# A change to a kernel

A Trainium2 kernel in Tile. Each change is traced through the code before it is run; then its result is given, and at the end why.

## The inputs

From the reference program:

~~~python
D_MODEL = 1024
BATCH = 1
SEQ = 1024
DEPTH = 1
PLE_DIM = 256
POOL_GROUPS = 4
POOL_WIDTH = D_MODEL // 2
POOL_GROUP_DIM = POOL_WIDTH // POOL_GROUPS
POOL_WINDOWS = (2, 4, 8, 16)
MAX_WINDOW = 16
LRU_WIDTH = D_MODEL
LRU_HEADS = 8
LRU_HEAD_DIM = LRU_WIDTH // LRU_HEADS
CONV_WIDTH = 4
LRU_C = 8.0
N_BRANCHES = 2
D_FF = ((8 * D_MODEL // 3 + 255) // 256) * 256
RMS_EPS = 1e-6
IN_COLS = POOL_WIDTH + 2 * LRU_WIDTH + N_BRANCHES * D_MODEL
kernel_name = "hybrid_pool_rglru_gated_block"
_drawn_inputs = setup_inputs
def setup_inputs(seed: int = 0) -> dict:
    key = jax.random.key(seed)
    ks = jax.random.split(key, 32)
    f32 = jnp.float32
    nrm = lambda k, shape, fan_in: jax.random.normal(k, shape, f32) * (fan_in ** -0.5)
    gain = lambda k, shape: 1.0 + 0.02 * jax.random.normal(k, shape, f32)
    small = lambda k, shape: 0.02 * jax.random.normal(k, shape, f32)
    u = jax.random.uniform(ks[14], (DEPTH, LRU_WIDTH), f32, 0.9, 0.999)
    s = u ** (1.0 / LRU_C)
    lru_lambda = jnp.log(s) - jnp.log1p(-s)
    return {
        "x": jax.random.normal(ks[0], (BATCH, SEQ, D_MODEL), f32),
        "p": jax.random.normal(ks[1], (DEPTH, BATCH, SEQ, PLE_DIM), f32),
        "norm1_g": gain(ks[2], (DEPTH, D_MODEL)),
        "w_in": nrm(ks[3], (DEPTH, D_MODEL, IN_COLS), D_MODEL),
        "b_gate": small(ks[4], (DEPTH, N_BRANCHES, D_MODEL)),
        "pool_w": nrm(ks[5], (DEPTH, POOL_GROUPS, POOL_GROUP_DIM, POOL_GROUP_DIM), POOL_GROUP_DIM),
        "pool_scale": 1.0 + 0.1 * jax.random.normal(ks[6], (DEPTH, POOL_WIDTH), f32),
        "pool_proj": nrm(ks[7], (DEPTH, POOL_WIDTH, D_MODEL), POOL_WIDTH),
        "conv_w": nrm(ks[8], (DEPTH, CONV_WIDTH, LRU_WIDTH), CONV_WIDTH),
        "conv_b": small(ks[9], (DEPTH, LRU_WIDTH)),
        "w_rg": nrm(ks[10], (DEPTH, LRU_HEADS, LRU_HEAD_DIM, LRU_HEAD_DIM), LRU_HEAD_DIM),
        "b_rg": small(ks[11], (DEPTH, LRU_HEADS, LRU_HEAD_DIM)),
        "w_ig": nrm(ks[12], (DEPTH, LRU_HEADS, LRU_HEAD_DIM, LRU_HEAD_DIM), LRU_HEAD_DIM),
        "b_ig": small(ks[13], (DEPTH, LRU_HEADS, LRU_HEAD_DIM)),
        "lru_lambda": lru_lambda,
        "lru_proj": nrm(ks[15], (DEPTH, LRU_WIDTH, D_MODEL), LRU_WIDTH),
        "w_out": nrm(ks[16], (DEPTH, D_MODEL, D_MODEL), D_MODEL),
        "norm2_g": gain(ks[17], (DEPTH, D_MODEL)),
        "w_ffn_in": nrm(ks[18], (DEPTH, D_MODEL, 2 * D_FF), D_MODEL),
        "w_ffn_out": nrm(ks[19], (DEPTH, D_FF, D_MODEL), D_FF),
        "ple_norm_g": gain(ks[20], (DEPTH, D_MODEL)),
        "w_ple_gate": nrm(ks[21], (DEPTH, D_MODEL, D_MODEL), D_MODEL),
        "w_ple_proj": nrm(ks[22], (DEPTH, PLE_DIM, D_MODEL), PLE_DIM),
        "final_g": gain(ks[23], (D_MODEL,)),
    }
def setup_inputs(seed=0):
    import zlib
    import numpy as np
    out = dict(_drawn_inputs(seed))
    spreads = {}
    factors = {'norm1_g': 5.045,
     'b_gate': 8.0,
     'b_rg': 8.0,
     'b_ig': 8.0,
     'norm2_g': 4.582,
     'ple_norm_g': 8.0,
     'final_g': 2.904}
    for name, (base, spread) in spreads.items():
        noise = np.random.default_rng([zlib.crc32(name.encode()), seed]).standard_normal(out[name].shape)
        drawn = base * np.exp(spread * noise) if base else spread * noise
        out[name] = __import__('jax').numpy.asarray(drawn.astype(out[name].dtype))
    for name, factor in factors.items():
        out[name] = (out[name] * factor).astype(out[name].dtype)
    return out
~~~

## The kernel

This version passes the check below. Parts that the changes do not touch are left out, as marked.

~~~python
from collections import deque
from contextlib import ExitStack
import concourse.bass as bass
import concourse.tile as tile
from concourse import mybir
from concourse._compat import with_exitstack
F32 = mybir.dt.float32
BF16 = mybir.dt.bfloat16
F32R = mybir.dt.float32r
AF = mybir.ActivationFunctionType
ALU = mybir.AluOpType
ET = mybir.EngineType
P = 128
D = 1024
T = 1024
H = 512
KD = D // P
DFF = 2816
NJ = DFF // P
PLE = 256
KP = PLE // P
NG = 4
NH = 8
EPS = 1e-6
LRU_C = 8.0
# ... lines 26 to 34 stand in the diff
PRODUCT = {1: ("A11", "B11", "A"), 2: ("A12", "B21", "B"), 3: ("S4", "B22", "C"),
           4: ("A22", "T4", "A"), 5: ("S1", "T1", "C"), 6: ("S2", "T2", "A"), 7: ("S3", "T3", "A")}
# ... lines 37 to 42 stand in the diff
    nc = tc.nc
    act, dve, pool, pe = nc.scalar, nc.vector, nc.gpsimd, nc.tensor
    cp = ctx.enter_context(tc.tile_pool(name="cp", bufs=1))
    ap_ = ctx.enter_context(tc.tile_pool(name="ap", bufs=1))
    dp = ctx.enter_context(tc.tile_pool(name="dp", bufs=1, space=bass.MemoryType.DRAM))
    pp = ctx.enter_context(tc.tile_pool(name="pp", bufs=8, space=bass.MemoryType.PSUM))
    ctx.enter_context(tc.manual_schedule(engines={ET.PE, ET.SP, ET.DVE, ET.Activation, ET.Pool}))
    def at(name, dt=F32):
        return ap_.tile([P, T], dt, name=name, tag="a", bufs=NA)
    def ps():
        return pp.tile([P, H], F32, name="ps", tag="ps")
    def spill(name):
        return dp.tile([P, T], F32, name=name, tag=name)
    LOW, HIGH = slice(0, H), slice(H, T)
# ... lines 57 to 59 left out
    for _ in range(NWARM):
# ... lines 61 to 71 left out
    def col(base, i):
        return cv[:, base + i:base + i + 1]
    def hi(op, x):
        act.copy(op[:, :x.shape[1]], x)
    def lo(op, x):
        n = x.shape[1]
        dve.tensor_tensor(op[:, H:H + n], x, op[:, :n].bitcast(F32), ALU.subtract)
    def split(x, name):
        ops = at(name, F32R), at(name, F32R)
        for op, s in zip(ops, (LOW, HIGH)):
            hi(op, x[:, s])
        for op, s in zip(ops, (LOW, HIGH)):
            lo(op, x[:, s])
        return ops
    def split_scaled(x, scale, name):
        ops = at(name, F32R), at(name, F32R)
        for op, s in zip(ops, (LOW, HIGH)):
            act.activation(op[:, :H], x[:, s], AF.Copy, scale=scale)
        for op, s in zip(ops, (LOW, HIGH)):
            dve.scalar_tensor_tensor(op[:, H:], x[:, s], scale, op[:, :H].bitcast(F32), ALU.mult,
                                     ALU.subtract)
        return ops
    class Raw:
        def __init__(self, src):
            self.src, self.tile = src, None
        def load(self):
            if self.tile is None:
                n = self.src.shape[-1]
                self.tile = at("wr")
                nc.sync.dma_start(self.tile[:, :n], self.src)
    class Direct:
        def __init__(self, raw, a, b):
            self.raw, self.a, self.b = raw, a, b
        def load(self):
            self.raw.load()
        def first(self):
            self.x = self.raw.tile[:, self.a:self.b]
            self.op = at("w", F32R)
            hi(self.op, self.x)
        def second(self):
            lo(self.op, self.x)
            del self.x
# ... lines 114 to 129 stand in the diff
                dve.tensor_sub(s2, s1, a11)
                return s2
            if "s34" not in self.s:
# ... lines 133 to 142 stand in the diff
        def load(self):
            if self.name in ("A11", "A12"):
                self.pair.r1.load()
            else:
                self.pair.r2.load()
        def first(self):
            self.x = self.pair.sum_of(self.name)
            self.op = at("w", F32R)
            hi(self.op, self.x)
        def second(self):
            lo(self.op, self.x)
            del self.x
    def mm3(bank, wop, c, xop, first, last, more=False):
        a, b = wop[:, c * P:(c + 1) * P], wop[:, H + c * P:H + (c + 1) * P]
        pe.matmul(bank, a, xop[:, :H], start=first, stop=False, skip_group_check=more)
        pe.matmul(bank, a, xop[:, H:], start=False, stop=False, skip_group_check=more)
        pe.matmul(bank, b, xop[:, :H], start=False, stop=last, skip_group_check=more)
    def mm6(banks, wop, c, xops, first, last):
        a, b = wop[:, c * P:(c + 1) * P], wop[:, H + c * P:H + (c + 1) * P]
        for w, s, f, e in ((a, LOW, first, False), (a, HIGH, False, False), (b, LOW, False, last)):
# ... lines 163 to 181 stand in the diff
    units = []
    inserted = deque()
    def drive():
        wseq, place = [], {}
        for u in units:
            for w in u.wops:
                if id(w) not in place:
                    place[id(w)] = len(wseq)
                    wseq.append(w)
        loaded = made = done = 0
        at_w = 0
        before = None
        def after():
# ... lines 195 to 238 stand in the diff
        else:
            sq = at("sq")
            act.activation(sq, x, AF.Square)
            dve.tensor_add(ss, ss, sq)
    class Rstd:
        def __init__(self, ss, t0=0, t1=T):
            self.ss, self.t0, self.t1, self.n = ss, t0, t1, (t1 - t0) // P
        def sums(self, last=None):
            n = self.n
            m = ps()
            for i in range(n):
                t = self.t0 + i * P
# ... lines 251 to 263 left out
        def spread(self, r=None, keep=True):
            r = self.r if r is None else r
            rep = at("rstd") if keep else None
            for b in range(0, self.n, 4):
                bank = ps()
                n = min(4, self.n - b)
                for i in range(n):
                    pe.matmul(bank[:, i * P:(i + 1) * P],
                              r[:, b + i:b + i + 1].broadcast_to([P, P]), ident, start=True, stop=True)
                if not keep:
                    return bank
                act.copy(rep[:, self.t0 + b * P:self.t0 + (b + n) * P], bank[:, :n * P])
            return rep
    class Acts:
        def __init__(self):
            self.op = {}
            self.a, self.b, self.t12 = {}, {}, {}
        def put(self, k, name, x):
            op = at("x" + name, F32R)
            hi(op, x)
            self.op[name, k] = op
            return op, x
        def top(self, k, x):
# ... lines 287 to 322 stand in the diff
        def unit(i, q):
            wname, xname, bname = PRODUCT[q]
            w = Sum(ws[i], wname)
            def emit():
                if (i, bname) not in banks:
# ... lines 328 to 335 stand in the diff
                    outs[i] = out_of(i)
                outs[i](q, banks[i, bname])
# ... lines 338 to 347 stand in the diff
    class Plain:
        def __init__(self, then1, then2):
            self.then = then1, then2
            self.z, self.left = None, {2, 3}
        def __call__(self, q, bank):
            if self.z is None:
                self.z = at("z"), at("z")
            self.left.discard(q)
            z1, z2 = self.z
            if q == 1:
                act.copy(z1[:, LOW], bank)
            elif q == 2:
                dve.tensor_add(z1[:, LOW], z1[:, LOW], bank)
            elif q == 6:
                act.copy(z1[:, HIGH], bank)
            elif q == 3:
                dve.tensor_add(z1[:, HIGH], z1[:, HIGH], bank)
            elif q == 5:
                act.copy(z2[:, HIGH], bank)
            elif q == 7:
                dve.tensor_add(z2[:, HIGH], z2[:, HIGH], bank)
            else:
                act.copy(z2[:, LOW], bank)
                self.then[1](z2)
            if q in (2, 3) and not self.left:
# ... lines 373 to 426 stand in the diff
                xa.top(k, xk[k])
            elif name == "B21":
                normed(xk[4 + k], col(C_G1, 4 + k))
                xa.bottom(k, xk[4 + k])
        xa.make(name)
    sc = cp.tile([P, 8, NH], F32, name="sc")
    e_, d_, s_, s2, acc, mx, nsp, psp = (sc[:, i, :] for i in range(8))
    def softplus():
        lam = cv[:, C_LAM:C_LAM + NH]
# ... lines 436 to 442 stand in the diff
        pool.tensor_scalar(acc, s2, 1.0 / 17, 1.0 / 15, ALU.mult, ALU.add)
        for q in (13, 11, 9, 7, 5, 3, 1):
            pool.tensor_mul(acc, acc, s2)
            pool.tensor_scalar(acc, acc, 1.0 / q, None, ALU.add)
        pool.tensor_mul(acc, acc, s_)
        pool.tensor_scalar(mx, lam, -1.0, 0.0, ALU.mult, ALU.max)
        pool.tensor_add(acc, acc, acc)
        pool.tensor_add(acc, acc, mx)
        pool.tensor_scalar(nsp, acc, -LRU_C, None, ALU.mult)
        pool.tensor_scalar(psp, acc, LRU_C, None, ALU.mult)
        yield 0.4
    gl_spill = [spill(f"gl{c}") for c in range(NH)]
    y_spill = [spill(f"y{c}") for c in range(NH)]
    g_spill = [spill(f"g{i}") for i in range(16)]
    m_spill = [spill(f"mx{i}") for i in range(NG)]
    def chain(c, z):
        wr = at("wrg")
# ... lines 460 to 466 stand in the diff
                                     ALU.mult, ALU.add)
            yield 1.3
        w = at("wrgo", F32R)
        xo = at("xc0", F32R), at("xc1", F32R)
# ... lines 471 to 481 stand in the diff
            def emit():
                banks.extend((ps(), ps()))
                for i in (0, 1):
                    mm3(banks[i], w, i, xo[h], True, True)
            def post():
                s = (LOW, HIGH)[h]
                act.activation(r[:, s], banks[0], AF.Sigmoid, bias=col(C_BR, c))
                act.activation(ig[:, s], banks[1], AF.Sigmoid, bias=col(C_BI, c))
# ... lines 490 to 516 stand in the diff
        yield 2.3
        dve.tensor_mul(ig, ig, gl)
        yield 1.2
        nc.sync.dma_start(y_spill[c], ig)
        have.add(("y", c))
    wpo = {}
    def pooling(gi, z):
        w = 2 << gi
        wr = at("wrp")
        nc.sync.dma_start(wr[:, :P], w_pool[:, gi * P:(gi + 1) * P])
        cur = z
        for i in range(gi + 1):
            d = 1 << i
            nxt = at("ws")
            pool.tensor_copy(nxt[:, :d], cur[:, :d])
            dve.tensor_add(nxt[:, d:], cur[:, d:], cur[:, :T - d])
            cur = nxt
            yield 1.3
        dve.tensor_mul(cur[:, :w], cur[:, :w], icnt[:, :w])
        dve.tensor_sub(cur[:, :w], cur[:, :w], z[:, :w])
        dve.scalar_tensor_tensor(cur[:, w:], cur[:, w:], 1.0 / w, z[:, w:], ALU.mult, ALU.subtract)
        yield 1.6
        wo = at("wpo", F32R)
        xo = at("pl0", F32R), at("pl1", F32R)
# ... lines 541 to 547 stand in the diff
        yield 1.6
        banks = []
        mx_ = at("mx")
        def emit():
            banks.extend((ps(), ps()))
            mm6(banks, wo, 0, xo, True, True)
        def post():
            for b, s in zip(banks, (LOW, HIGH)):
                act.activation(mx_[:, s], b, AF.Copy, scale=col(C_PS, gi))
            nc.sync.dma_start(m_spill[gi], mx_)
            have.add(("mx", gi))
        inserted.append(Unit([], emit, post))
        yield 0.5
    ZP, ZL, ZG, ZS = 0, 4, 12, 20
# ... lines 562 to 567 stand in the diff
            act.activation(z, z, AF.Gelu_apprx_tanh)
            nc.sync.dma_start(gl_spill[i - ZG], z)
            have.add(("gl", i - ZG))
        def gate(z):
            act.activation(z, z, AF.Sigmoid, bias=col(C_BG, i - ZS))
            nc.sync.dma_start(g_spill[i - ZS], z)
        return gate if i >= ZS else gelu if i >= ZG else lru if i >= ZL else pool_
    zs = []
    rest = [(ZP, ZP + 1), (ZP + 2, ZP + 3)] + [(ZS + i, ZS + i + 1) for i in range(0, 16, 2)]
    for c in range(0, NH, 2):
        zs += [(ZL + c, ZL + c + 1), (ZG + c, ZG + c + 1)] + rest[:2]
        rest = rest[2:]
    zs += rest
    background.append(softplus())
    strassen(xa, [(w_in[a], w_in[b]) for a, b in zs],
             lambda i: Plain(then(zs[i][0]), then(zs[i][1])), pre_z)
    def plain(srcs, nk, xs_of, done, pre=None, cols=0):
        for m, src in enumerate(srcs):
            raws = Raw(src)
            banks = {}
            parts = [(a, min(a + 4, nk)) for a in range(0, nk, 4)]
            for a, b in parts:
                w = Direct(raws, a * P, b * P)
                def emit(m=m, w=w, a=a, b=b, banks=banks):
                    if a == 0:
                        banks[m] = ps(), ps()
                    xs = xs_of()
                    for k in range(a, b):
                        mm6(banks[m], w.op, k - a, xs[k], k == 0, k == nk - 1)
                def post(m=m, b=b, banks=banks):
                    if b == nk:
                        done(m, banks[m])
                def before(m=m, a=a):
                    if pre is not None:
                        pre(m, a)
                units.append(Unit([w], emit, post, before, us=1.36 * (b - a)))
    mixed, ys = {}, {}
    t0 = {}
    gate_of = {}
    def load_gate(i):
        gate_of[i] = at("g")
        nc.sync.dma_start(gate_of[i], g_spill[i])
# ... lines 610 to 637 stand in the diff
            load_gate(m + 1)
    def done_pproj(m, banks):
        g = gate_of.pop(m)
        for b, s in zip(banks, (LOW, HIGH)):
            dve.tensor_mul(g[:, s], g[:, s], b)
        t0[m] = g
    plain([w_pproj[m] for m in range(KD)], NG, lambda: mixed, done_pproj, pre_pproj)
# ... lines 645 to 653 stand in the diff
        g = gate_of.pop(8 + m)
        for b, s in zip(banks, (LOW, HIGH)):
            dve.tensor_mul(g[:, s], g[:, s], b)
        dve.tensor_add(g, g, t0.pop(m))
        ms[m] = split(g, "m")
    plain([w_lru[m] for m in range(KD)], KD, lambda: ys, done_lru, pre_lru)
    h_spill = [spill(f"h{m}") for m in range(KD)]
    va = Acts()
    xr = {}
    def load_xr(m):
        xr[m] = at("xr")
# ... lines 665 to 689 left out
    plain([w_out[m] for m in range(KD)], KD, lambda: ms, done_out, pre_out)
    f_spill = [spill(f"f{j}") for j in range(NJ)]
    def pre_fin(name):
        if name == "B11":
            if "pre" in state:
                return
            state["pre"] = True
        elif name != "T1":
            va.make(name)
        if name == "B21":
            state["norm2"].sums()
            n2 = state["norm2"]
            ratio = cp.tile([P, 8], F32, name="ratio")
            dve.reciprocal(ratio, norm1.r)
            dve.tensor_mul(ratio, ratio, n2.r)
            state["ratio"] = ratio
        if name == "T2":
# ... lines 707 to 713 stand in the diff
            g, u = self.g, self.u
            if q == 1:
                act.copy(g[:, LOW], bank)
            elif q == 2:
                dve.tensor_add(g[:, LOW], g[:, LOW], bank)
            elif q == 6:
                act.copy(g[:, HIGH], bank)
            elif q == 3:
                dve.tensor_add(g[:, HIGH], g[:, HIGH], bank)
            elif q == 5:
                act.copy(u[:, HIGH], bank)
            elif q == 7:
# ... lines 726 to 778 stand in the diff
        nc.sync.dma_start(es[m], e_spill[m])
    def ple_gate(m, s, bank, ss, last=False):
        hm = hs[m][:, s]
        g = state["gp"] = at("pg")
        g = g[:, :H]
        dve.tensor_mul(g, bank, state["rstd3"][:, s])
# ... lines 785 to 823 left out
    plain([w_pg[m] for m in range(KD - NHOLD)], KD, lambda: v2, done_pg, pre_pg)
# ... lines 825 to 829 left out
    for p, s in enumerate((LOW, HIGH)):
        for m in range(KD - NHOLD, KD):
            bank = []
            def emit(p=p, m=m, bank=bank):
                bank.append(ps())
                for k in range(KD):
                    if p == 1 and m == KD - NHOLD and k == 5:
                        halves[0] = Rstd(state["ss4"], 0, H)
                        halves[0].sums()
                    mm3(bank[0], tails[m][k // 4].op, k % 4, v2[k][p], k == 0, k == KD - 1)
                if p == 1 and m == KD - NHOLD:
                    rep = halves[0].spread(keep=False)
                    todo.extend((rep, i, LOW) for i in range(KD))
            def post(p=p, m=m, s=s, bank=bank):
                end = p == 1 and m == KD - 1
# ... lines 845 to 852 left out
                rep = n4.spread(keep=False)
                for i in range(KD):
                    store(rep, i, HIGH)
            def pre(p=p, m=m):
# ... lines 857 to 860 left out
def kernel(**inputs):
# ... lines 862 to 865 left out
    def cols(v):
        return v.reshape(-1, P).T
    def tiles(w):
        k, m = w.shape
        return np.ascontiguousarray(
            w.reshape(k // P, P, m // P, P).transpose(2, 1, 0, 3)).reshape(m // P, P, k)
    vec = np.concatenate([
        cols(a["norm1_g"][0]), cols(a["b_gate"][0].reshape(-1)), cols(a["pool_scale"][0]),
# ... lines 874 to 879 stand in the diff
        "vec": vec,
        "w_in": tiles(a["w_in"][0]),
        "w_rgig": np.concatenate([a["w_rg"][0], a["w_ig"][0]], axis=2),
        "w_pool": a["pool_w"][0].transpose(1, 0, 2).reshape(P, NG * P),
        "w_pproj": tiles(a["pool_proj"][0]),
# ... lines 885 to 891 stand in the diff
    arrays = {k: np.ascontiguousarray(v) for k, v in arrays.items()}
    nc = bacc.Bacc("TRN2", target_bir_lowering=False, num_devices=1)
    args = [nc.dram_tensor(k, v.shape, F32, kind="ExternalInput").ap() for k, v in arrays.items()]
    args.append(nc.dram_tensor("outT", (KD, P, T), F32, kind="ExternalOutput").ap())
# ... lines 896 to 899 left out
    return np.ascontiguousarray(got.reshape(D, T).T).reshape(1, T, D)
~~~

## The check

Each version is built for the chip and then run in the instruction-level simulator with its race detector on. The run must end, and the outputs must be finite and agree with the reference within bounds. A version can fail by a data race, a semaphore race, a deadlock, NaN or inf, wrong values, a read of memory that it has not written, or a refusal by the build. The simulator fills memory that was never written with NaN and refuses most reads of bytes that still belong to an earlier tile. Tile gives a tile its slot at its first write; tiles of one tag take their slots in the order in which the code first writes them, while other ready work may be reordered; a deadlock over slots is found when the kernel is built. The race detector takes semaphore waits and drains, with what follows from them, as order. Queue order serves between TensorE's matmuls and transposes, except in the row-tile case below; on another engine it does not order a compute instruction's write after an earlier compute instruction's read, whatever the distance. It also counts as data races, when nothing orders them, two engines on one PSUM bank and 32-partition quadrant, reads included; two matmuls from different row tiles of one tiling mode into one bank and quadrant; and two Pool instructions in which different Q7 cores both read or both write the same 16 partitions, the cores being counted from each operand's start partition. A wait on an engine's compute instruction covers its earlier compute instructions. Most reads of SBUF or PSUM bytes last written under another tensor's name are refused, padding included.

## Change 1, to the kernel above

~~~diff
--- before.py
+++ after.py
@@ -26,9 +26,10 @@
 NA = 51
 NWARM = 10
 NHOLD = 4
-CHUNKS = ((0, 8), (8, 16), (16, 22))
+CHUNKS = ((0, 4), (4, 8), (8, 11))
 AHEAD = 2
 LOADS = 5
+RATE = 0.5
 C_G1, C_BG, C_PS, C_CW, C_CB, C_BR, C_BI, C_LAM, C_G2, C_G3, C_GF = (
     0, 8, 24, 28, 60, 68, 76, 84, 92, 100, 108)
 NCONST = 116
@@ -37,6 +38,7 @@
 class Unit:
     def __init__(self, wops, emit, post=None, pre=None, us=2.7):
         self.wops, self.emit, self.post, self.pre, self.us = wops, emit, post, pre, us
+        self.ahead, self.loads = AHEAD, LOADS
 @with_exitstack
 def hybrid_block(ctx: ExitStack, tc: tile.TileContext, xT, pT, vec, w_in, w_rgig, w_pool,
                  w_pproj, w_lru, w_out, w_fin, w_fout, w_pg, w_pp, outT):
@@ -114,16 +116,19 @@
     class PairOf:
         def __init__(self, src1, src2):
             self.r1, self.r2, self.s = Raw(src1), Raw(src2), {}
+            self.n = src1.shape[-1] // 2
         def sum_of(self, name):
-            a11, a12 = self.r1.tile[:, LOW], self.r1.tile[:, HIGH]
-            a21, a22 = self.r2.tile[:, LOW], self.r2.tile[:, HIGH]
+            n = self.n
+            low, high = slice(0, n), slice(H, H + n)
+            a11, a12 = self.r1.tile[:, :n], self.r1.tile[:, n:2 * n]
+            a21, a22 = self.r2.tile[:, :n], self.r2.tile[:, n:2 * n]
             if name[0] == "A":
                 return {"A11": a11, "A12": a12, "A21": a21, "A22": a22}[name]
             if name in ("S1", "S2"):
                 if "s12" not in self.s:
                     self.s["s12"] = at("s12")
                 t = self.s["s12"]
-                s1, s2 = t[:, LOW], t[:, HIGH]
+                s1, s2 = t[:, low], t[:, high]
                 if name == "S1":
                     dve.tensor_add(s1, a21, a22)
                     return s1
@@ -133,10 +138,10 @@
                 self.s["s34"] = at("s34")
             t = self.s["s34"]
             if name == "S3":
-                dve.tensor_sub(t[:, LOW], a11, a21)
-                return t[:, LOW]
-            dve.tensor_sub(t[:, HIGH], a12, self.s["s12"][:, HIGH])
-            return t[:, HIGH]
+                dve.tensor_sub(t[:, low], a11, a21)
+                return t[:, low]
+            dve.tensor_sub(t[:, high], a12, self.s["s12"][:, high])
+            return t[:, high]
     class Sum:
         def __init__(self, pair, name):
             self.pair, self.name = pair, name
@@ -163,19 +168,37 @@
             for bank, xop in zip(banks, xops):
                 pe.matmul(bank, w, xop[:, s], start=f, stop=e)
     background = deque()
+    have = set()
     credit = [0.0]
+    def step(g):
+        try:
+            return next(g)
+        except StopIteration:
+            background.remove(g)
+            return 0.0
     def run_background(us):
-        credit[0] = min(credit[0] + us, 4.0)
-        while background and credit[0] > 0:
-            g = background[0]
-            try:
-                cost = next(g)
-            except StopIteration:
-                background.popleft()
-                continue
-            credit[0] -= cost
-            if len(background) > 1:
-                background[0], background[1] = background[1], background[0]
+        credit[0] = min(credit[0] + us, 3.0)
+        waiting = []
+        while credit[0] > 0:
+            g = next((g for g in list(background)[:3] if g not in waiting), None)
+            if g is None:
+                return
+            cost = step(g)
+            if cost is None:
+                waiting.append(g)
+            else:
+                credit[0] -= cost
+                if g in background and len(background) > 1 and background[0] is g:
+                    background[0], background[1] = background[1], background[0]
+    def force(*keys):
+        while any(k not in have for k in keys):
+            assert background or inserted, keys
+            for g in list(background)[:3]:
+                step(g)
+            while inserted:
+                u = inserted.popleft()
+                u.emit()
+                u.post()
     def finish(g):
         for _ in g:
             pass
@@ -195,44 +218,32 @@
             if before is not None and before.post is not None:
                 before.post()
         for u in units:
-            while True:
-                extra = inserted.popleft() if inserted else None
-                if extra is None:
-                    break
+            while inserted:
                 after()
-                before = extra
-                extra.emit()
-                run_background(0.5)
+                before = inserted.popleft()
+                before.emit()
             after()
             before = u
             for w in u.wops:
                 at_w = max(at_w, place[id(w)])
-            ahead = getattr(u, "ahead", AHEAD)
-            while loaded < len(wseq) and loaded <= at_w + ahead + 1 + LOADS:
+            last = min(at_w + u.ahead, len(wseq) - 1)
+            while loaded < len(wseq) and loaded <= last + 1 + u.loads:
                 wseq[loaded].load()
                 loaded += 1
-            while done < len(wseq) and done <= at_w + ahead:
-                if made <= done:
-                    wseq[made].first()
-                    made += 1
+            while done < made and done <= last:
                 wseq[done].second()
                 done += 1
-                if made < len(wseq) and made <= at_w + ahead + 1:
-                    wseq[made].first()
-                    made += 1
+            while made < len(wseq) and made <= last + 1:
+                wseq[made].first()
+                made += 1
+            while done <= at_w:
+                wseq[done].second()
+                done += 1
             if u.pre is not None:
                 u.pre()
-            run_background(u.us * 0.42)
+            run_background(u.us * RATE)
             u.emit()
         after()
-    def need(key):
-        while key not in have:
-            g = background[0]
-            try:
-                next(g)
-            except StopIteration:
-                background.popleft()
-    have = set()
     def add_square(x, ss, first):
         if first:
             act.activation(ss, x, AF.Square)
@@ -287,36 +298,38 @@
             self.a[k] = x
         def bottom(self, k, x):
             self.b[k] = x
+        def source(self, k, name):
+            a, b = self.a.get(k), self.b.get(k)
+            if name == "B11":
+                return a[:, LOW]
+            if name == "B21":
+                return b[:, LOW]
+            if name == "B22":
+                return b[:, HIGH]
+            if name == "T1":
+                self.t12[k] = at("t12")
+                x = self.t12[k][:, LOW]
+                dve.tensor_sub(x, a[:, HIGH], a[:, LOW])
+            elif name == "T2":
+                x = self.t12[k][:, HIGH]
+                dve.tensor_sub(x, b[:, HIGH], self.t12[k][:, LOW])
+            elif name == "T3":
+                x = a[:, HIGH]
+                dve.tensor_sub(x, b[:, HIGH], x)
+            else:
+                x = b[:, LOW]
+                dve.tensor_sub(x, x, self.t12[k][:, HIGH])
+            return x
         def make(self, name):
             before = None
             for k in range(4):
-                a, b = self.a.get(k), self.b.get(k)
-                if name == "B11":
-                    x = a[:, LOW]
-                elif name == "T1":
-                    self.t12[k] = at("t12")
-                    x = self.t12[k][:, LOW]
-                    dve.tensor_sub(x, a[:, HIGH], a[:, LOW])
-                elif name == "B21":
-                    x = b[:, LOW]
-                elif name == "T2":
-                    x = self.t12[k][:, HIGH]
-                    dve.tensor_sub(x, b[:, HIGH], self.t12[k][:, LOW])
-                elif name == "B22":
-                    x = b[:, HIGH]
-                elif name == "T3":
-                    x = a[:, HIGH]
-                    dve.tensor_sub(x, b[:, HIGH], x)
-                else:
-                    x = b[:, LOW]
-                    dve.tensor_sub(x, x, self.t12[k][:, HIGH])
-                now = self.put(k, name, x)
+                now = self.put(k, name, self.source(k, name))
                 if before is not None:
                     lo(*before)
                 before = now
             lo(*before)
     ORDER = ("B11", "T1", "B21", "T2", "B22", "T3", "T4")
-    def strassen(acts, pairs, out_of, pre=None):
+    def strassen(acts, pairs, out_of, pre=None, nk=4):
         ws = [PairOf(*p) for p in pairs]
         banks = {}
         outs = {}
@@ -328,8 +341,8 @@
                     banks[i, bname] = ps()
                 bank = banks[i, bname]
                 first = q in (1, 2, 5)
-                for k in range(4):
-                    mm3(bank, w.op, k, acts.op[xname, k], first and k == 0, k == 3,
+                for k in range(nk):
+                    mm3(bank, w.op, k, acts.op[xname, k], first and k == 0, k == nk - 1,
                         not first)
             def post():
                 if i not in outs:
@@ -338,10 +351,13 @@
             u = Unit([w], emit, post)
             if pre is not None and i == 0:
                 u.pre = lambda: pre(xname)
+            elif i == len(pairs) - 1 and q == 6:
+                u.pre = lambda: have.add(("end", id(acts)))
             return u
         n = len(pairs)
-        seq = [(i, q) for q in (1, 5, 2, 6, 3, 7) for i in (0, 1)] + [(2, 1), (0, 4), (1, 4)]
-        for i in range(2, n - 1):
+        seq = [(i, q) for q in (1, 5, 2, 6, 3, 7) for i in range(3)] + [(3, 1)]
+        seq += [(i, 4) for i in range(3)]
+        for i in range(3, n - 1):
             seq += [(i, 5), (i, 2), (i, 6), (i, 3), (i, 7), (i + 1, 1), (i, 4)]
         seq += [(n - 1, q) for q in (5, 6, 3, 7, 2, 4)]
         units.extend(unit(i, q) for i, q in seq)
@@ -373,54 +389,49 @@
                 self.then[0](z1)
     ps_raw = [at("pr") for _ in range(KP)]
     xk = [at("x") for _ in range(KD)]
-    nc.sync.dma_start(ps_raw[0], pT[0])
-    wpp = [Raw(w_pp[m]) for m in range(KD)]
-    wpp_ops = [Direct(r, 0, PLE) for r in wpp]
-    wpp[0].load()
-    nc.sync.dma_start(ps_raw[1], pT[1])
+    wpp_ops = [Direct(Raw(w_pp[m]), 0, PLE) for m in range(KD)]
+    for k in range(KP):
+        nc.sync.dma_start(ps_raw[k], pT[k])
+        wpp_ops[k].load()
     act.dma_start(cv, vec)
-    wpp[1].load()
-    for k in range(2):
+    for k in range(KD):
         nc.sync.dma_start(xk[k], xT[k])
-    wpp[2].load()
-    wpp[3].load()
+        if KP + k < KD:
+            wpp_ops[KP + k].load()
     e_spill = [spill(f"e{m}") for m in range(KD)]
     pops = [split(r, "p") for r in ps_raw]
     ss1 = at("ss")
     norm1 = Rstd(ss1)
-    def load_x(k):
-        nc.sync.dma_start(xk[k], xT[k])
+    state = {}
     def ple_unit(m):
         banks = []
         w = wpp_ops[m]
         def emit():
             banks.extend((ps(), ps()))
-            if m == KD - 1:
+            if m == 5:
                 norm1.sums()
             for k in range(KP):
                 mm6(banks, w.op, k, pops[k], k == 0, k == KP - 1)
+            if m == 6:
+                state["rstd1"] = norm1.spread()
         def post():
             e = at("e")
             act.copy(e[:, LOW], banks[0])
             dve.tensor_copy(e[:, HIGH], banks[1])
             nc.sync.dma_start(e_spill[m], e)
         def pre():
-            if m < 3:
-                load_x(2 + 2 * m)
-                load_x(3 + 2 * m)
-            add_square(xk[m], ss1, m == 0)
+            if m < KD // 2:
+                for k in (2 * m, 2 * m + 1):
+                    add_square(xk[k], ss1, k == 0)
         u = Unit([w], emit, post, pre)
-        u.ahead = 3 if m < 3 else 9
+        u.ahead = 2 if m < 4 else 2 * m - 5
         return u
     for m in range(KD):
         units.append(ple_unit(m))
     xa = Acts()
-    state = {}
     def normed(x, g):
         dve.scalar_tensor_tensor(x, x, g, state["rstd1"], ALU.mult, ALU.mult)
     def pre_z(name):
-        if "rstd1" not in state:
-            state["rstd1"] = norm1.spread()
         for k in range(4):
             if name == "B11":
                 normed(xk[k], col(C_G1, k))
@@ -436,7 +447,7 @@
         act.activation(e_, lam, AF.Abs)
         act.activation(e_, e_, AF.Exp, scale=-1.0)
         pool.tensor_scalar(d_, e_, 2.0, None, ALU.add)
-        yield 0.4
+        yield None
         dve.reciprocal(d_, d_)
         pool.tensor_mul(s_, e_, d_)
         pool.tensor_mul(s2, s_, s_)
@@ -460,7 +471,7 @@
         nc.sync.dma_start(wr[:, :2 * P], w_rgig[c])
         xc = at("xc")
         act.activation(xc, z, AF.Identity, scale=col(C_CW, 3 * NH + c), bias=col(C_CB, c))
-        yield 1.2
+        yield None
         for j in (2, 1, 0):
             d = 3 - j
             dve.scalar_tensor_tensor(xc[:, d:], z[:, :T - d], col(C_CW, j * NH + c), xc[:, d:],
@@ -471,11 +482,12 @@
         hi(w, wr[:, :2 * P])
         hi(xo[0], xc[:, LOW])
         hi(xo[1], xc[:, HIGH])
-        yield 0.8
+        yield None
         lo(w, wr[:, :2 * P])
         lo(xo[0], xc[:, LOW])
+        yield 1.1
         lo(xo[1], xc[:, HIGH])
-        yield 1.6
+        yield 0.7
         r, ig = at("r"), at("ig")
         def half(h):
             banks = []
@@ -490,27 +502,27 @@
                 have.add(("rg", c, h))
             return Unit([], emit, post)
         inserted.append(half(0))
-        yield 0.3
+        yield None
         inserted.append(half(1))
         while ("rg", c, 1) not in have:
-            yield 0.7
+            yield None
         th, q = at("th"), at("q")
         act.activation(th, r, AF.Tanh, scale=psp[:, c:c + 1])
         act.activation(r, r, AF.Exp, scale=nsp[:, c:c + 1])
-        yield 1.2
         act.activation(q, r, AF.Square)
         dve.tensor_mul(ig, ig, xc)
         yield 1.2
+        yield None
         dve.scalar_tensor_tensor(th, q, 1.0, th, ALU.add, ALU.mult)
         dve.tensor_scalar(th, th, 0.0, None, ALU.max)
         yield 1.9
         act.activation(th, th, AF.Sqrt)
         pool.memset(th[:, 0:1], 1.0)
+        while ("gl", c) not in have:
+            yield None
         gl = at("gl")
-        while ("gl", c) not in have:
-            yield 0.5
         nc.sync.dma_start(gl, gl_spill[c])
-        yield 1.2
+        yield None
         dve.tensor_mul(ig, ig, th)
         yield 1.2
         dve.tensor_tensor_scan(ig, r, ig, 0.0, ALU.mult, ALU.add)
@@ -541,7 +553,7 @@
         hi(wo, wr[:, :P])
         hi(xo[0], cur[:, LOW])
         hi(xo[1], cur[:, HIGH])
-        yield 0.8
+        yield None
         lo(wo, wr[:, :P])
         lo(xo[0], cur[:, LOW])
         lo(xo[1], cur[:, HIGH])
@@ -562,6 +574,8 @@
     def then(i):
         def lru(z):
             background.append(chain(i - ZL, z))
+            if i == ZL + NH - 1:
+                background.append(begin_mixed())
         def pool_(z):
             background.append(pooling(i, z))
         def gelu(z):
@@ -610,28 +624,25 @@
     def reload(src, into, key, name):
         x = at(name)
         nc.sync.dma_start(x, src)
-        yield 0.2
-        into[key] = split(x, name)
+        yield None
+        yield None
+        ops = into[key] = at(name, F32R), at(name, F32R)
+        hi(ops[0], x[:, LOW])
+        hi(ops[1], x[:, HIGH])
+        yield None
+        lo(ops[0], x[:, LOW])
+        lo(ops[1], x[:, HIGH])
+        have.add((name, "op", key))
         yield 1.4
-    def start_mixed():
-        while background:
-            run_background(1e9)
-        for u in inserted:
-            pass
+    def begin_mixed():
+        while ("end", id(xa)) not in have or any(("mx", g) not in have for g in range(NG)):
+            yield None
+        for gi in range(NG):
+            background.append(reload(m_spill[gi], mixed, gi, "mx"))
+        load_gate(0)
     def pre_pproj(m, a):
         if m == 0:
-            while any(("y", c) not in have for c in range(NH)) or any(
-                    ("mx", g) not in have for g in range(NG)):
-                if background:
-                    credit[0] = 0
-                    run_background(3.0)
-                while inserted:
-                    e = inserted.popleft()
-                    e.emit()
-                    e.post()
-            for gi in range(NG):
-                finish(reload(m_spill[gi], mixed, gi, "mx"))
-            load_gate(0)
+            force(*[("y", c) for c in range(NH)], *[("mx", "op", g) for g in range(NG)])
             for c in range(NH):
                 background.append(reload(y_spill[c], ys, c, "y"))
         if m + 1 < KD:
@@ -645,9 +656,10 @@
     ms = {}
     def pre_lru(m, a):
         if m == 0 and a == 0:
-            while background:
-                run_background(1e9)
+            force(*[("y", "op", c) for c in range(4)])
             load_gate(8)
+        if m == 0 and a == 4:
+            force(*[("y", "op", c) for c in range(4, NH)])
         if a == 0 and m + 1 < KD:
             load_gate(8 + m + 1)
     def done_lru(m, banks):
@@ -707,7 +719,7 @@
             state["rep2"] = state["norm2"].spread(state["ratio"])
     class Gated:
         def __init__(self, j):
-            self.j, self.g, self.u = j, None, None
+            self.j, self.g, self.u, self.left = j, None, None, 7
         def __call__(self, q, bank):
             if self.g is None:
                 self.g, self.u = at("fg"), at("fu")
@@ -726,53 +738,90 @@
                 dve.tensor_add(u[:, HIGH], u[:, HIGH], bank)
             else:
                 dve.tensor_mul(u[:, LOW], bank, state["rep2"][:, LOW])
-            self.seen = getattr(self, "seen", 0) + 1
-            if self.seen == 7:
-                rep = state["rep2"]
-                dve.tensor_mul(g, g, rep)
-                act.activation(g, g, AF.Silu)
-                dve.tensor_mul(u[:, HIGH], u[:, HIGH], rep[:, HIGH])
+            self.left -= 1
+            if not self.left:
                 background.append(self.last())
         def last(self):
-            yield 0.1
-            dve.tensor_mul(self.u, self.u, self.g)
+            rep, g, u = state["rep2"], self.g, self.u
+            dve.tensor_mul(g, g, rep)
+            act.activation(g, g, AF.Silu)
+            dve.tensor_mul(u[:, HIGH], u[:, HIGH], rep[:, HIGH])
+            yield 1.9
+            yield None
+            dve.tensor_mul(u, u, g)
+            f_tile[self.j] = u
             yield 1.2
-            nc.sync.dma_start(f_spill[self.j], self.u)
-            have.add(("f", self.j))
+            if self.j % 2:
+                background.append(hidden_ops(self.j // 2))
+    f_tile = {}
+    f_spill = {(n, k): dp.tile([P, T], F32R, name=f"f{n}_{k}", tag=f"f{n}_{k}")
+               for n in ORDER for k in range(NJ // 2)}
+    def hidden_ops(k):
+        acts = Acts()
+        acts.top(k, f_tile.pop(2 * k))
+        acts.bottom(k, f_tile.pop(2 * k + 1))
+        for name in ORDER:
+            x = acts.source(k, name)
+            yield 0.7
+            op, _ = acts.put(k, name, x)
+            yield None
+            lo(op, x)
+            nc.sync.dma_start(f_spill[name, k], op)
+            yield 0.7
+        have.add(("f", k))
     strassen(va, [(w_fin[j], w_fin[NJ + j]) for j in range(NJ)], Gated, pre_fin)
-    hs, fs = {}, {}
-    v2 = {}
+    hs, v2 = {}, {}
+    class Loaded:
+        def __init__(self, k0, n):
+            self.k0, self.n, self.op = k0, n, {}
+        def make(self, name):
+            for k in range(self.n):
+                self.op[name, k] = at("f" + name, F32R)
+                nc.sync.dma_start(self.op[name, k], f_spill[name, self.k0 + k])
+    class Residual:
+        def __init__(self, c, i):
+            self.c, self.i, self.left = c, i, [4, 3]
+        def __call__(self, q, bank):
+            h = hs[2 * self.i], hs[2 * self.i + 1]
+            for t, s in {1: ((0, LOW),), 2: ((0, LOW),), 6: ((0, HIGH),), 3: ((0, HIGH),),
+                         5: ((1, HIGH),), 7: ((1, HIGH),), 4: ((1, LOW),)}[q]:
+                dve.tensor_add(h[t][:, s], h[t][:, s], bank)
+                self.left[t] -= 1
+                if not self.left[t] and self.c == len(CHUNKS) - 1:
+                    done_fout(2 * self.i + t)
+    def done_fout(m):
+        if "ss3" not in state:
+            state["ss3"] = at("ss")
+            first = True
+        else:
+            first = False
+        v2[m] = split_scaled(hs[m], col(C_G3, m), "v2")
+        add_square(hs[m], state["ss3"], first)
+    def load_h(i):
+        for m in (2 * i, 2 * i + 1):
+            hs[m] = at("h")
+            nc.sync.dma_start(hs[m], h_spill[m])
+    for c, (k0, k1) in enumerate(CHUNKS):
+        acts = Loaded(k0, k1 - k0)
+        def pre_fout(name, c=c, acts=acts, k1=k1):
+            if (c, name) in have:
+                return
+            have.add((c, name))
+            force(*[("f", k) for k in range(k1)])
+            acts.make(name)
+            if c == 0 and name == "B11":
+                load_h(0)
+                load_h(1)
+            if c == 0 and name == "T1":
+                load_h(2)
+                load_h(3)
+        strassen(acts, [(w_fout[2 * i, :, k0 * 2 * P:k1 * 2 * P],
+                         w_fout[2 * i + 1, :, k0 * 2 * P:k1 * 2 * P]) for i in range(KD // 2)],
+                 lambda i, c=c: Residual(c, i), pre_fout, k1 - k0)
     def run_all():
         while background:
-            run_background(1e9)
-    def pre_fout(c, m, a):
-        j0, j1 = CHUNKS[c]
-        if m == 0 and a == 0:
-            run_all()
-            if c == 0:
-                for j in range(j0, j1):
-                    finish(reload(f_spill[j], fs, j, "f"))
-            if c + 1 < len(CHUNKS):
-                for j in range(*CHUNKS[c + 1]):
-                    background.append(reload(f_spill[j], fs, j, "f"))
-        if c == 0 and a == 0:
-            for i in ((0, 1) if m == 0 else (m + 1,)):
-                if i < KD:
-                    hs[i] = at("h")
-                    nc.sync.dma_start(hs[i], h_spill[i])
-    def done_fout(c, m, banks):
-        for b, s in zip(banks, (LOW, HIGH)):
-            dve.tensor_add(hs[m][:, s], hs[m][:, s], b)
-        if c == len(CHUNKS) - 1:
-            if m == 0:
-                state["ss3"] = at("ss")
-            v2[m] = split_scaled(hs[m], col(C_G3, m), "v2")
-            add_square(hs[m], state["ss3"], m == 0)
-    for c, (j0, j1) in enumerate(CHUNKS):
-        plain([w_fout[m, :, j0 * P:j1 * P] for m in range(KD)], j1 - j0,
-              lambda j0=j0, j1=j1: [fs[j] for j in range(j0, j1)],
-              lambda m, banks, c=c: done_fout(c, m, banks),
-              lambda m, a, c=c: pre_fout(c, m, a))
+            for g in list(background)[:3]:
+                step(g)
     es = {}
     def load_e(m):
         es[m] = at("e")
@@ -874,6 +923,7 @@
         cols(a["conv_w"][0].reshape(-1)), cols(a["conv_b"][0]), cols(a["b_rg"][0].reshape(-1)),
         cols(a["b_ig"][0].reshape(-1)), cols(a["lru_lambda"][0]), cols(a["norm2_g"][0]),
         cols(a["ple_norm_g"][0]), cols(a["final_g"])], axis=1)
+    blocks = [2 * k + i for k0, k1 in CHUNKS for i in (0, 1) for k in range(k0, k1)]
     arrays = {
         "xT": a["x"][0].T.reshape(KD, P, T),
         "pT": a["p"][0, 0].T.reshape(KP, P, T),
@@ -885,7 +935,7 @@
         "w_lru": tiles(a["lru_proj"][0]),
         "w_out": tiles(a["w_out"][0]),
         "w_fin": tiles(a["w_ffn_in"][0]),
-        "w_fout": tiles(a["w_ffn_out"][0]),
+        "w_fout": tiles(a["w_ffn_out"][0].reshape(NJ, P, D)[blocks].reshape(DFF, D)),
         "w_pg": tiles(a["w_ple_gate"][0]),
         "w_pp": tiles(a["w_ple_proj"][0]),
     }
~~~

### Trace

**1. Hunks in order.**
- Constants: `CHUNKS` becomes ((0,4),(4,8),(8,11)), and `RATE` is new.
- `Unit` gains `ahead` and `loads`.
- `PairOf` takes half-width `n` from its source. Its sums use columns `:n` and `H:H+n` of tag "a" tiles.
- `run_background`, `step` and `force` replace the old loop and `need`. `None` now means waiting.
- `drive` reorders `second()` and `first()`.
- `Acts.source` is split out of `make`. `strassen` takes `nk`, and its opening batch grows from two pairs to three (PSUM tag "ps", 8 banks).
- The prologue loads are reordered, and norm1's `sums` and `spread` move into PLE units 5 and 6.
- Chains and pooling have new yields. `begin_mixed` starts the reloads.
- `Gated.last` keeps hidden tiles in SBUF. `hidden_ops` builds Strassen operands and spills them to new F32R DRAM tiles `f_spill[name, k]`.
- `Loaded` reads them back into F32R tiles. `Residual` and `strassen` replace the plain FFN-out.
- Host: rows of `w_ffn_out` are permuted by `blocks`.

**2. Does the narrow chunk index correctly?** For chunk (8,11) the source is `w_fout[2 * i, :, k0 * 2 * P:k1 * 2 * P]`, columns 2048 to 2816, which is 768 wide, so n = 384. `Raw.load` fills `[:, :768]`, a11 is `:384` and a12 is `384:768`. `hi` writes `op[:, :384]` and `lo` writes `op[:, 512:896]`. `mm3` with c = 0..2 reads up to 384 and 896. In chunk (0,4) n = 512, as in the earlier code. Every byte read is written.

**3. Does the host permutation match?** For chunk (0,4) `blocks` gives 0,2,4,6 and then 1,3,5,7. `hidden_ops(k)` puts hidden tile 2k on top and 2k+1 at the bottom. A11 therefore meets even blocks and A12 odd ones. The last chunk gives 16,18,20,17,19,21, and `range(8, 11)` uses tiles 16..21. The sums agree.

**4. Three pairs in the opening batch: are eight banks enough?** q = 1 opens A0, A1, A2 and q = 5 opens C0, C1, C2, six in all. q = 2 opens B0, B1, B2, making nine names. Product 2 is the only user of B. `after()` emits B0's post before unit (1,2) emits, and B1's post before (2,2). B2 therefore takes the slot that B0 released, and nothing B0 waits for comes later.

In `pre_fin`, `sums` uses one extra bank at "B21", with six open, and `spread` two at "T2", with the B banks already used up. At (3,1) the C banks have had their q = 3 posts, except C2, whose post precedes the q = 7 units. No cycle appears here.

**5. Norm order in the prologue.** PLE units 0..3 run `add_square` on x tiles 2m and 2m+1, all eight. Unit 5 emits `norm1.sums()`, which makes `r`, and unit 6 emits `spread`. `pre_z` first reads `state["rstd1"]` after unit 7. The name is set in time.

**6. Can `force` spin for ever?** At `pre_pproj` it needs y for 8 chains and ("mx","op",g). `begin_mixed` waits for ("end", id(xa)), set by the `pre` of pair 17's product 6, which precedes the first pproj unit. It also waits for all "mx", which come from pooling posts that `force` drains through `inserted`. At most one of the three front generators is `begin_mixed`. The others wait only for "rg" posts, which the same loop emits, or for "gl", already issued since all z units are done. Each pass makes progress, and the reloads appended afterwards finish.

`need` is gone. Whether an unprinted line still calls it cannot be seen.

**7. The hidden operands: in-place values.** `source` for T3 overwrites a's HIGH after T1 has read it. T4 overwrites b's LOW after B21 has been copied and its `lo` emitted. T2 uses `t12` LOW, and T4 uses `t12` HIGH. `put` then `lo` write columns 0:512 and 512:1024 of `op`, so the spilled 1024 columns are all written. The values are right.

**8. Are the new DMAs legal for their queue?** The spill is `nc.sync.dma_start(f_spill[name, k], op)`. Its source is `op = at("x" + name, F32R)`, and its destination is `dp.tile([P, T], F32R, ...)`. The return is `nc.sync.dma_start(self.op[name, k], f_spill[name, self.k0 + k])`, with destination `at("f" + name, F32R)`.

The question is whether equal dtypes make this a plain copy. The Trainium skill's DMA page says not: a float32r source is read as float32, so a float32r destination always counts as a cast. It also says that casts during a DMA belong to SWDGE, issued from GpSimd, and that this split is enforced at build time. Both DMAs here are issued from `nc.sync`, which is HWDGE. Neither side is bitcast to F32.

Do other printed DMAs have such a destination? `Raw.load` fills `at("wr")`, F32. `reload` fills `at(name)`, F32, and only then makes F32R operands with `hi` and `lo`. `spill` tiles are F32, and e, g, h and gl are F32. None of the printed loads writes F32R by DMA, so these are the first.

Is the line reached? `strassen(va, ...)` queues 11 pair units per half-pair; `NJ` is 22. After j = 0 and j = 1 finish, `last` sees `self.j % 2` true at j = 1 and appends `hidden_ops(0)`. `run_background`, or at latest `force(("f", k))` in `pre_fout`, steps it to its first `dma_start`, with name "B11". It is reached unconditionally.

**9. Remaining places.** `Residual.left` starts at [4, 3]: products 1, 2, 6, 3 touch tile 0 and 5, 7, 4 touch tile 1, which agrees. `load_h` issues at B11 and T1 of chunk 0, the one at B11 before the first `Residual` call for pair 0 reads `hs`: its post follows B11's `pre`. Pair 2's first post comes after (2,1), ahead of the T1 `pre`? Order is (0,1),(1,1),(2,1),(0,5): `after()` for (2,1) runs at the start of (0,5)'s trip, before `u.pre()`, and there `hs[4]` is read.

With `load_h(0)` and `load_h(1)` only hs[0..3] exist at that point, and pair 2 needs hs[4]. The drive loop calls `after()` first, and `Residual` for i = 2 evaluates `hs[4], hs[5]`, which would be a KeyError while building. Unless `after` (lines 195 on, partly unseen) delays the post, this also stops the build, later than step 8.

**10. Weighing.** The step 8 DMA is issued while the FFN-in units are traced, before any schedule or slot check and before FFN-out. Slot pressure on `NA` = 51 cannot be totalled, and would only show later. The forecast is that the build refuses the HWDGE transfer into a float32r destination, at the first hidden operand spill. The missing `hs[4]` lies behind it, and would also end in the build.

Verdict before the run: the build refuses it (chance of passing: 5 in 100).

### Result

The version was refused by the build.

~~~text
ValueError: only gpsimd can initiate dmas that cast (dtypes that differ, or float32r to float32r), but attempted to cast in_=AP(tensor=Tile(name='xB11_5685', shape=VecI64([128, 1024]), dtype=dt.float32r, base_partition=0, manual_sbuf_range=None, manual_base_name=None, donated_from=None), offset=0, ap=[[1024, 128], [1, 1024]], const_val=None, runtime_checks=(), dep_tracking_offset=None) to out=AP(tensor=Tile(name='fB11_0_229', shape=VecI64([128, 1024]), dtype=dt.float32r, base_partition=0, manual_sbuf_range=None, manual_base_name=None, donated_from=None), offset=0, ap=[[1024, 128], [1, 1024]], const_val=None, runtime_checks=(), dep_tracking_offset=None)
  line 244, in drive: run_background(u.us * RATE)
  line 186, in run_background: cost = step(g)
  line 175, in step: return next(g)
  line 769, in hidden_ops: nc.sync.dma_start(f_spill[name, k], op)
~~~

## Trying a fix

Step 8 found it: the message's `xB11_5685` is `op` at line 769, `fB11_0_229` is `f_spill["B11", 0]`, both float32r. Both float32r transfers need the Pool queue. Step 9's missing `hs[4]`, hidden behind, needs `load_h(2)` under "B11".

~~~diff
--- before.py
+++ after.py
@@ -767,5 +767,5 @@
             yield None
             lo(op, x)
-            nc.sync.dma_start(f_spill[name, k], op)
+            pool.dma_start(f_spill[name, k], op)
             yield 0.7
         have.add(("f", k))
@@ -778,5 +778,5 @@
             for k in range(self.n):
                 self.op[name, k] = at("f" + name, F32R)
-                nc.sync.dma_start(self.op[name, k], f_spill[name, self.k0 + k])
+                pool.dma_start(self.op[name, k], f_spill[name, self.k0 + k])
     class Residual:
         def __init__(self, c, i):
@@ -813,6 +813,6 @@
                 load_h(0)
                 load_h(1)
+                load_h(2)
             if c == 0 and name == "T1":
-                load_h(2)
                 load_h(3)
         strassen(acts, [(w_fout[2 * i, :, k0 * 2 * P:k1 * 2 * P],
~~~

The message allows GpSimd to issue float32r transfers, and the operands keep that dtype on both sides. `hs[4]` and `hs[5]` now exist before the post of (2, 1), and `hs[6]` before (3, 1). The main risk is slot pressure on `NA` = 51: one chunk holds 28 loaded operands and 8 h tiles, plus weights, sums and any unfinished hidden operands. That total was never reached in the failed build, so a slot deadlock may still show. Chance of passing: 62 in 100.

The patched version deadlocked.

~~~text
DeadlockException: Deadlock detected!
Tile xB22_5390 (needed by I-5391, InstTensorCopy from kernel.py::77) is waiting for a slot of tag 'a' of pool 'ap' (bufs=51); all of that tag's slots are held by fg_5111, fg_5132, fg_5153, fu_5112, fu_5133, fu_5154, rstd_5314, s34_5294, s34_5343, s34_5361, t12_4803, t12_4807, t12_4812, t12_4817, w_5296, w_5345, w_5363, w_5380, wr_4856, wr_4892, wr_4925, wr_4961, wr_4994, wr_5340, xB11_4791, xB11_4793, xB11_4796, xB11_4799, xB21_5211, xB21_5213, xB21_5216, xB21_5219, xB22_5382, xB22_5384, xB22_5387, xT1_4805, xT1_4809, xT1_4814, xT1_4819, xT2_5299, xT2_5302, xT2_5306, xT2_5310, xr_4528, xr_4530 [cut]
If the tiles on a line above must be live at the same time, raise bufs= for their tag or give some of them another tag.
  line 946, in kernel: with tile.TileContext(nc) as tc:
~~~

### A second try, on top of the first

The run shows the first fault gone: the build accepted the float32r transfers and traced on. A slot fault that the refusal hid now shows. The fourth `xB22` operand finds all 51 slots of tag "a" held. The printed names are 45, and the list is cut after two `xr`; the other six are likely the rest of the eight norm-2 tiles. Three opening pairs hold three `fg`, three `fu`, three `s34` and six `wr`, where two pairs hold fewer; `for i in range(3)` set this off. With 20 operands, 8 `xr`, 4 `t12`, 4 `w` and `rstd_5314` the demand is 52. That last tile is `rep2`, made at "T2" but first read by the post of product 4. A repair has to supply one slot at "B22". Making `rep2` at "T4" does so and keeps the three pairs.

~~~diff
--- before.py
+++ after.py
@@ -716,5 +716,5 @@
             dve.tensor_mul(ratio, ratio, n2.r)
             state["ratio"] = ratio
-        if name == "T2":
+        if name == "T4":
             state["rep2"] = state["norm2"].spread(state["ratio"])
     class Gated:
~~~

Without `rep2` the peak at "B22" is 51, exactly `NA`. At "T3" and "T4" each new operand soon frees an old tile, which keeps those stages near 49. The T4 `pre` precedes every read of `rep2`, and four open banks leave room for its two. The remaining risk is later: hidden operands beside 28 held ones during FFN-in, then 8 h tiles in FFN-out, which comes near the limit, and values not yet tested. Chance of passing: 57 in 100.

The patched version passed the check.

The pass confirms that GpSimd may carry the float32r transfers and that `rep2` at "T4" leaves enough slots; it was not run on a chip. The patch cures the faults; it gives up the SP queue for the 77 spills and 77 loads. "Both float32r transfers need the Pool queue" holds only while they keep that dtype. No run tested the `load_h(2)` hunk alone. The second try guessed that the six unlisted tiles were `xr`. Its "six `wr`" for three opening pairs is wrong, though the total of 52 stands: `wr_5340` is the first raw tile of pair 3, loaded for (3, 1) at the trip of (1, 6), and pair 0's first raw tile is free after its S3, so the opening pairs hold five.

## Why change 1 failed

The deciding rule stands in the first message and in the Trainium skill's DMA page: a float32r destination always counts as a cast, even from a float32r source, and only GpSimd may issue a cast. The earlier kernel never met it, since `spill` tiles are F32 and `reload` loads an F32 tile before making F32R operands.

The second fault has its own rule: tiles of one tag that are live together may not outnumber its `bufs`. A tile made before its first reader needs it holds a slot for that whole time. Two opening pairs had left room for the early `rep2`.

On a chip. The build refuses this version, so no program exists and nothing reaches a chip.

The trace in hindsight. The trace's forecast was right, and step 8 decided it. The trace left the slot pressure on `NA` open in step 10, and the second run showed it as a deadlock.

- Step 8 is false in "11 pair units per half-pair": the list has `NJ` = 22 pairs of 7 products, 154 units.
- Step 4 is false in "except C2": the q = 3 post of pair 2 runs at the (0,7) trip, so C2 too is done before (3,1).
- Step 9 is false in "partly unseen": the diff prints the body of `after`, which calls `before.post()` at once.

Step 9's second fault therefore follows from the code: `hs[4]` is read before `load_h(2)`. No run showed it, since the first try moved that call to "B11". The patched version built to the end, so the unseen callers of `need` in step 6 did no harm.

To carry over. When a change sends float32r operand tiles through DRAM, check the dtype at both ends of each DMA against its issuing queue: a float32r destination counts as a cast even from a float32r source, and casts need GpSimd. By the printed message a DMA from a float32r source to a float32 destination is a cast too, since the dtypes differ. When it also widens a batch, recount the live tiles of the shared tag at each stage.
